# A change to a kernel

A Trainium2 kernel in raw Bass. Each change is traced through the code before it is run; then its result is given, and at the end why.

## The inputs

From the reference program:

~~~python
D_MODEL = 1024
BATCH = 1
SEQ = 512
DEPTH = 1
D_MIX = D_MODEL
D_A = D_MIX // 2
D_B = D_MIX - D_A
HEAD_DIM = 64
N_GROUPS_A = D_A // HEAD_DIM
N_GROUPS_B = D_B // HEAD_DIM
K_SHORT = 3
K_CONFORMER = 31
K_FFN = 3
D_FF = 2816
D_IN = 3 * D_A + 2 * D_B
RMS_EPS = 1e-6
LN_EPS = 1e-5
DEPTH_2 = 2
CHUNK = 64
N_MIXERS = 2
RET_HEADS = 4
RET_DK = D_MODEL // RET_HEADS
RET_DV = 2 * RET_DK
RET_QK = RET_HEADS * RET_DK
RET_VW = RET_HEADS * RET_DV
ROPE_BASE = 10000.0
ATT_HEADS = 16
ATT_DH = D_MODEL // ATT_HEADS
PAST_CHUNKS = 8
BAND_PAST = PAST_CHUNKS * CHUNK
BAND = (PAST_CHUNKS + 1) * CHUNK
MAX_REL = 256
REL_TABLE = MAX_REL + CHUNK
D_FF_2 = 4 * D_MODEL
EPS = 1e-6
_drawn_inputs = setup_inputs
def setup_inputs(seed=0):
    out = dict(first_inputs(seed))
    for name, value in second_inputs(seed + 1).items():
        if name != "x":
            out[name + "_2"] = value
    return out
def setup_inputs(seed=0):
    import zlib
    import numpy as np
    out = dict(_drawn_inputs(seed))
    spreads = {}
    factors = {'ln_b_b': 4.739,
     'ret_gn_g_2': 13.802,
     'att_rel_bias_2': 64.0,
     'mlp_norm_g_2': 4.615,
     'att_w_in_2': 3.485,
     'att_w_out_2': 3.43}
    for name, (base, spread) in spreads.items():
        noise = np.random.default_rng([zlib.crc32(name.encode()), seed]).standard_normal(out[name].shape)
        drawn = base * np.exp(spread * noise) if base else spread * noise
        out[name] = __import__('jax').numpy.asarray(drawn.astype(out[name].dtype))
    for name, factor in factors.items():
        out[name] = (out[name] * factor).astype(out[name].dtype)
    return out
~~~

## The kernel

This version passes the check below. Parts that the changes do not touch are left out, as marked.

~~~python
from contextlib import ExitStack
import concourse.bass as bass
from concourse import mybir
import numpy as np
F32 = mybir.dt.float32
F32R = mybir.dt.float32r
ALU = mybir.AluOpType
ACT = mybir.ActivationFunctionType
P = 128
SEQ = 512
D = 1024
KT = D // P
ST = SEQ // P
# ... lines 14 to 16 left out
TAPS = 31
# ... lines 18 to 20 left out
ATT_HEADS = 16
# ... lines 22 to 39 left out
FIRST_TAP = [0, 0, TENSOR_TAPS, TENSOR_TAPS]
# ... lines 41 to 53 left out
NATURAL = list(range(KT))
# ... lines 55 to 57 left out
class Count:
    def __init__(self):
        self.n, self.turn, self.per = 0, None, 0
    def value(self, off=0):
        return self.n + off if self.turn is None else self.turn * self.per + (self.n + off)
    def beyond(self, k):
        return self.turn is not None or self.n > k
class Counts:
# ... lines 66 to 68 left out
        self.block, self.unit = Count(), Count()
# ... lines 70 to 77 left out
    def now(self, sem):
        return self.of[sem].value()
    def own(self):
        return self.latest, self.of[self.latest].value()
    def repeat(self, turns, body):
        every = [*self.of.values(), self.block, self.unit]
        before = [x.n for x in every]
# ... lines 85 to 95 left out
def build(nc, phases, x_in, w_in, w_out, w_gate, w_up, w_down, ret_w_in, ret_w_out, att_w_in,
# ... lines 97 to 100 left out
    with ctx:
# ... lines 102 to 113 left out
        k_parts = sb("k_parts", [P, 4, SEQ], F32R)
        kh, kl = k_parts[:, 0:2, :], k_parts[:, 2:4, :]
# ... lines 116 to 125 left out
        with ExitStack() as early:
            work = early.enter_context(nc.sbuf_tensor("work", [P, 8448], F32))
            tap_w = early.enter_context(nc.sbuf_tensor("tap_w", [P, 4, 2, P], F32))
        sb("work_in_attention", [P, 7176])
        ko = sb("k_odd", [P, 4, SEQ], F32R)
        ps = ctx.enter_context(nc.psum_tensor("ps", [P, 8, SEQ], F32))
# ... lines 132 to 169 left out
        unit_done = sem("unit_done")
        unit_taken = sem("unit_taken")
        x_added = sem("x_added")
        x_ready = sem("x_ready")
        hid_ready = sem("hid_ready")
        hi_made = sem("hi_made")
# ... lines 176 to 188 left out
        dve_step = sem("dve_step")
# ... lines 190 to 209 left out
        k_copied = [sem(f"k_copied{t}") for t in range(2)]
        mix_copied = sem("mix_copied")
        mix_added = sem("mix_added")
        mix_ready = sem("mix_ready")
# ... lines 214 to 226 left out
        def _(sp):
            c = Counts(sp, sems)
            def load(matrix, k0, nk, c0, width):
                slot = c.block.n % 2
                if c.block.beyond(1):
                    sp.wait_ge(w_lo, 2 * c.block.value(-1))
# ... lines 233 to 293 left out
            for ready, n in enumerate(OUT_BY_SP):
                sp.wait_ge(out_ready, ready + 1)
# ... lines 296 to 313 left out
        def _(pe):
            c = Counts(pe, sems)
            banks = [4]
            def product(o, a, b, first, last):
                nc.tensor.matmul(o, a[0], b[0], start=first, stop=False, skip_group_check=True)
                nc.tensor.matmul(o, a[0], b[1], start=False, stop=False, skip_group_check=True)
                return nc.tensor.matmul(o, a[1], b[0], start=False, stop=last, skip_group_check=True)
            def weights(slot, width):
                return [t[:, slot, :].rearrange("p (k c) -> p k c", c=width) for t in (wh, wl)]
            def unit8(rhs, nk=KT, fresh=None, slot=None, half=None, ahead=1, between=None):
                slot = c.unit.n // 2 % 2 if slot is None else slot
                half = c.unit.n % 2 if half is None else half
                pe.wait_ge(w_lo, c.unit.value(ahead))
                others = banks[0] - 1 if fresh is None else fresh
                if c.unit.beyond(others):
                    pe.wait_ge(unit_taken, c.unit.value(-others))
                w = weights(slot, 256)
                for k in range(nk):
                    if between and k == nk // 2:
                        between()
                    a = [t[:, k, HALF * half:HALF * (half + 1)] for t in w]
# ... lines 335 to 344 stand in the diff
                        pe.wait_ge(ready, c.next(ready))
                    if last and (m, k) == (0, 3):
                        pe.wait_ge(*last)
                    f = half + 2 * m
                    a = [t[:, k, P * f:P * (f + 1)] for t in w]
                    bank = (2 * half if bank0 is None else bank0) + m
                    mm = product(ps[:, bank, :], a, [t[:, k0 + k, :] for t in rhs], k == 0, k == 3)
                mm.then_inc(unit_done, c.made(unit_done))
                c.unit.n += 1
            def unit_v(lhs):
                slot, half = c.unit.n // 2 % 2, c.unit.n % 2
                pe.wait_ge(w_lo, c.unit.value(2 - half))
                pe.wait_ge(unit_taken, c.unit.value(1 - banks[0]))
# ... lines 358 to 366 left out
            def unit_value(n):
                slot, half = c.unit.n // 2 % 2, c.unit.n % 2
                pe.wait_ge(w_lo, c.unit.value(2 - half))
                if n < 2:
                    pe.wait_ge(unit_taken, c.unit.value(n - 2))
# ... lines 372 to 389 left out
            def spread(parts=1, signal=stats_done, bank=5):
# ... lines 391 to 395 left out
                mm.then_inc(signal, c.made(signal))
# ... lines 397 to 409 left out
            X, H = (xh, xl), (hh, hl)
            def unit_pair(rhs, nk=KT, order=None, ready=None, fresh=False, across=False, between=None):
                order = order or list(range(nk))
                late = nk // 2
                for part in (order[:-late], order[-late:]):
                    for n in range(2):
# ... lines 416 to 418 left out
                        if first:
                            pe.wait_ge(w_lo, c.unit.value(1 + (2 * n if across else n)))
                            others = 1 if fresh else banks[0] - 1 - n
                            if c.unit.beyond(others):
                                pe.wait_ge(unit_taken, c.unit.value(-others))
                        slot, half = (c.unit.n // 2 + n) % 2 if across else c.unit.n // 2 % 2, 0 if across else n
                        w = weights(slot, 256)
                        for k in part:
                            if n == 0:
                                pe.wait_ge(ready, c.next(ready))
# ... lines 429 to 434 left out
            def first_units(order, double=False):
                unit_pair(X, order=order, ready=x_ready, fresh=True, between=lambda: stats(r_bc if double else None))
                unit8(X, between=spread)
                unit8(X)
            order = NATURAL
# ... lines 440 to 442 left out
            for f in phases:
                if f == "mix":
                    unit_pair(X, order=order, ready=x_ready, fresh=True)
                    unit8(X, between=stats)
                    unit8(X, between=spread)
                    for u in range(4, MIX_UNITS):
                        unit8(X)
                        for g in taps_after(u):
                            if g == 0:
                                pe.wait_ge(u_ready, 1)
                            pe.wait_ge(taps_made, c.next(taps_made))
                            for m in range(2):
                                mm = nc.tensor.matmul(ps[:, 6 + m, :], tap_w[:, g % 4, m, :], upad[:, 2 + m, g:g + SEQ],
# ... lines 456 to 462 stand in the diff
                                              skip_group_check=True)
                    mm.then_inc(stats_done, c.made(stats_done))
                    unit4(H, 0)
                    stats()
                    unit4(H, 0)
                    spread()
                    unit4(H, 0)
                    unit4(H, 4, ready=hid_ready)
                    for _ in range(3):
                        unit4(H, 4)
                    order = K4_ORDER
                if f == "ffn":
                    def chunk(i, tiles=8, first=False):
                        if first:
                            first_units(order)
                        for _ in range(4 if first else 0, 2 * tiles):
                            unit8(X)
                        unit_pair(H, tiles, ready=hid_ready)
                        for _ in range(6):
                            unit8(H, tiles)
# ... lines 483 to 485 left out
                    order = NATURAL
                if f == "ret":
                    def head(h, first=False):
# ... lines 489 to 498 left out
                        for j in range(ST):
                            n = SEQ - P * j
                            for t in range(2):
                                mm = product(ps[:, 4 + j, 0:n], [v[:, t, P * j:P * (j + 1)] for v in (kh, kl)],
# ... lines 503 to 505 left out
                        unit8(X, fresh=1)
                        pe.wait_ge(unit_taken, c.unit.value(-1))
# ... lines 508 to 518 left out
                        pe.wait_ge(o_copied, c.next(o_copied, 2))
                        pe.wait_ge(p_ready, c.next(p_ready, 4))
                        for j in range(4):
                            for i in range(ST):
                                mm = nc.tensor.transpose(ps[:, 4 + j, P * i:P * (i + 1)],
# ... lines 524 to 530 stand in the diff
                    c.repeat(RET_HEADS - 1, head)
                    order = K4_ORDER
                if f in ("mlp0", "mlp1"):
                    def chunk(i, first=False):
                        if first:
                            first_units(order)
                        for _ in range(4 if first else 0, 8):
                            unit8(X)
                        unit_pair(H, ready=hid_ready)
                        for _ in range(6):
                            unit8(H)
                    chunk(0, True)
                    c.repeat(MLP_CHUNKS - 1, chunk)
                    order = NATURAL
                if f == "att":
                    banks[0] = 2
                    def qk_unit(n, between=None):
# ... lines 548 to 558 stand in the diff
                        for i in SCORES:
                            bank, at = SCORES[i]
                            n = P * (i + 1)
                            if i == 0 and h:
                                pe.wait_ge(s_taken, ST * h)
# ... lines 564 to 571 left out
                    def turn(h):
                        pe.wait_ge(p_ready, c.next(p_ready))
                        for bank, at, n in TURNED:
                            if bank == SCORES[1][0] and h + 1 < ATT_HEADS:
# ... lines 576 to 584 left out
                    def mix(h):
# ... lines 586 to 588 left out
                        for j in range(ST):
                            n = SEQ - P * j
                            both = av[:, j, P * (h % 4):P * (h % 4 + 1)]
# ... lines 592 to 602 left out
                    pe.wait_ge(unit_taken, c.unit.n - 1)
# ... lines 604 to 608 left out
                    for h in range(1, ATT_HEADS):
# ... lines 610 to 620 left out
                        if last_group and s == 1:
                            scores(h + 1)
                            pe.wait_ge(mix_ready, 8)
                            unit4_narrow(s - 1)
                        else:
# ... lines 626 to 629 left out
                            if h + 1 < ATT_HEADS:
                                scores(h + 1)
                        if s == 1:
                            pe.wait_ge(unit_taken, v_units)
                        mix(h - 1)
                        turn(h)
                    unit4_narrow(3)
# ... lines 637 to 643 stand in the diff
            last_stats()
            keep_warm(WARM_LAST)
            spread(ST, r_spread)
            spread(0, r_spread, 6)
        @block.scalar
        def _(act):
# ... lines 650 to 657 left out
            def convert(n=1):
                for _ in range(n):
                    place = c.of[w_hi]
                    halves = place.n
                    if place.turn is None and halves >= 2 * n_blocks:
                        return
                    slot, half = halves // 2 % 2, halves % 2
                    act.wait_ge(w_landed[slot], place.value(-(halves % 4)) * 4 + 16)
# ... lines 666 to 668 left out
            def after_unit():
                act.wait_ge(unit_done, c.next(unit_done))
                c.unit.n += 1
                convert()
# ... lines 673 to 675 left out
            def hi_of(dst, src):
                act.wait_ge(to_hi, c.next(to_hi))
                nc.scalar.activation(dst, src, ACT.Copy).then_inc(hi_made, c.made(hi_made))
            def prep(d, place, kind, name, row):
                act.wait_ge(x_added, c.next(x_added))
                if kind == "norm":
                    nc.scalar.activation(xh[:, d, :], x[:, d, :], ACT.Copy, scale=prow(name, row + d)).then_inc(hi_made, c.made(hi_made))
                signal = last_square if kind == "final" and place == KT - 1 else curve_made
                nc.scalar.activation(squares[:, 2 * (place % 2), :], x[:, d, :], ACT.Square).then_inc(signal, c.made(signal))
                if kind == "norm":
                    return
                act.wait_ge(signal, c.now(signal))
                if kind == "final":
                    nc.scalar.activation(x[:, d, :], x[:, d, :], ACT.Copy, scale=prow(name, row + d)).then_inc(hi_made, c.made(hi_made))
                    return
                nc.scalar.activation(x[:, d, :], x[:, d, :], ACT.Copy, scale=prow("norm_final_g", d)).then_inc(act_step, c.made(act_step))
                act.wait_ge(act_step, c.now(act_step))
                nc.scalar.activation(xh[:, d, :], x[:, d, :], ACT.Copy, scale=prow(name, row + d)).then_inc(hi_made, c.made(hi_made))
# ... lines 694 to 708 stand in the diff
                act.wait_ge(unit_done, c.unit.value(1))
                u, half = c.unit.n, c.unit.n % 2
                for m in range(2):
                    s = 2 * half + m
                    last = nc.scalar.activation(dst[:, s, c0:c0 + 256], ps[:, u % banks[0], 256 * m:256 * (m + 1)],
                                                ACT.Copy, scale=rc[:, s:s + 1])
                last.then_inc(hi_made, c.made(hi_made))
            def spread_bias(n):
                q = P // BIAS_PIECES
                skewed = bass.AP(bias_rows.tensor, P - 1 - q * n, [[EXT, ATT_HEADS], [-1, q], [1, SEQ]])
# ... lines 719 to 739 left out
            for f in phases:
                nxt = next_prep(f)
                if f == "mix":
                    make_root()
                    for u in range(MIX_UNITS):
                        after_unit()
                        for g in taps_after(u + 1):
                            for m in range(2):
                                last = nc.scalar.activation(tap_w[:, g % 4, m, :], ident[:, :], ACT.Copy,
                                                            scale=prow("conv_b_w", 4 * g + 2 + m))
                            last.then_inc(taps_made, c.made(taps_made))
                        if u in (3, 7):
                            for t in range(2):
                                act.wait_ge(unit_taken, c.unit.value(t - 1))
                                nc.scalar.activation(gbuf[:, t, :], gbuf[:, t, :], ACT.Sigmoid).then_inc(curve_made, c.made(curve_made))
                        if u >= 16:
                            act.wait_ge(unit_taken, c.unit.value())
                            nc.scalar.activation(hh[:, u - 16, :], ybuf[:, u % 2, :], ACT.Copy).then_inc(hi_made, c.made(hi_made))
# ... lines 758 to 764 left out
                    for t in range(4):
# ... lines 766 to 768 left out
                        act.wait_ge(*c.own())
                        nc.scalar.activation(hh[:, 4 + t, :], cacc[:, t, :], ACT.Copy).then_inc(hi_made, c.made(hi_made))
# ... lines 771 to 798 left out
                if f == "ret":
                    def head(h, prepare=None):
# ... lines 801 to 806 left out
                        def v_unit(n):
                            act.wait_ge(unit_done, c.next(unit_done))
                            for s in (2 * n - 4, 2 * n - 3) if n >= 2 else ():
                                last = nc.scalar.activation(hh[:, 4 + s, :], ps[:, s, :], ACT.Copy, scale=rc[:, s:s + 1])
                            if n >= 2:
                                last.then_inc(hi_made, c.made(hi_made))
# ... lines 813 to 817 left out
                        for j in range(ST):
                            act.wait_ge(to_hi, c.next(to_hi))
                            cut = slice(BY_KEY[j], BY_KEY[j] + SEQ - P * j)
                            nc.scalar.activation(pth[:, cut], ptf[:, cut], ACT.Copy).then_inc(hi_made, c.made(hi_made))
# ... lines 822 to 830 left out
                        act.wait_ge(unit_taken, c.unit.value(0))
# ... lines 832 to 845 left out
                if f in ("mlp0", "mlp1"):
# ... lines 847 to 850 left out
                    def chunk(i, prepare=None, first=False):
                        for u in range(8):
                            for _ in range((2, 0, 1, 1, 1, 1, 1, 1)[u] if first else 1):
                                after_unit()
                            hi_of(hh[:, u, :], hval[:, u % 2, :])
                        out_units8(prepare)
# ... lines 857 to 861 left out
                if f == "att":
# ... lines 863 to 866 left out
                        c.unit.n += 1
                        convert((1, 0, 2, 1)[n])
                    def qk_hi(n, later=0):
                        act.wait_ge(unit_taken, c.unit.value(-later))
# ... lines 871 to 884 stand in the diff
                            s = 2 * n + m
                            each = ps[:, c.unit.n % banks[0], 256 * m:256 * (m + 1)].rearrange("p (h d) -> p h d", h=4)
                            last = nc.scalar.activation(av_part(s, 0), each, ACT.Copy, scale=rc[:, s:s + 1])
                        last.then_inc(hi_made, c.made(hi_made))
# ... lines 889 to 891 left out
                    def exps(h):
                        act.wait_ge(to_curve, c.next(to_curve))
                        for i in range(ST):
                            cut = slice(BY_QUERY[i], BY_QUERY[i] + P * (i + 1))
                            last = nc.scalar.activation(probs[:, h % 2, cut], probs[:, h % 2, cut], ACT.Exp,
                                                        bias=nmx[:, i:i + 1], accum_out=rs[:, i:i + 1])
                        last.then_inc(curve_made, c.made(curve_made))
                        if h + 4 < ATT_HEADS:
                            load_bias(h + 4)
                    def probs_hi():
                        for bank, at, n in TURNED:
                            act.wait_ge(turned, c.next(turned))
                            nc.scalar.activation(pth[:, at:at + n], ps[:, bank, 0:n], ACT.Copy).then_inc(hi_made, c.made(hi_made))
                    def mixed_copy(h):
                        act.wait_ge(mixed_done, c.next(mixed_done))
                        if h >= 2:
                            act.wait_ge(mix_ready, h - 1)
                        nc.scalar.activation(mixed[h % 2][64:P, :], ps[64:P, 7, :], ACT.Copy).then_inc(mix_copied, 1)
                    def mixed_hi(h):
                        rows = slice(64 * (h % 2), 64 * (h % 2) + 64)
                        act.wait_ge(mix_added, h + 1)
                        nc.scalar.activation(hh[rows, h // 2, :], mixed[h % 2][rows, :], ACT.Copy).then_inc(hi_made, c.made(hi_made))
                    qk_done(0)
                    qk_done(1)
                    qk_hi(0, 1)
# ... lines 917 to 929 stand in the diff
                    probs_hi()
                    for h in range(1, ATT_HEADS):
                        s, last_group = h % 4, h >= ATT_HEADS - 4
                        if s == 0:
                            qk_unit(3)
# ... lines 935 to 941 stand in the diff
                        if s == 1 and h > 1:
                            v_unit(1)
                        if last_group and s == 1:
                            exps(h + 1)
                            after_unit()
                            mixed_copy(h - 1)
                        else:
                            if last_group:
                                after_unit()
                            else:
                                qk_unit(s - 1)
                            mixed_copy(h - 1)
# ... lines 954 to 960 stand in the diff
                    mixed_copy(ATT_HEADS - 1)
                    mixed_hi(ATT_HEADS - 1)
                    banks[0] = 4
                    out_units4(nxt)
            make_root()
            act.wait_ge(hi_made, c.now(hi_made))
# ... lines 967 to 972 left out
        def _(dve):
# ... lines 974 to 978 left out
            def refine(signal=dve_step):
                dve.wait_ge(curve_made, c.next(curve_made))
                V.reciprocal(rc, root).then_inc(dve_step, c.made(dve_step))
                dve.wait_ge(dve_step, c.now(dve_step))
                V.tensor_tensor(t4, rc, rc, ALU.mult).then_inc(dve_step, c.made(dve_step))
                dve.wait_ge(dve_step, c.now(dve_step))
                V.tensor_tensor(t4, t4, ms, ALU.mult).then_inc(dve_step, c.made(dve_step))
                dve.wait_ge(dve_step, c.now(dve_step))
                V.tensor_scalar(t4, t4, -0.5, 1.5, ALU.mult, ALU.add).then_inc(dve_step, c.made(dve_step))
                dve.wait_ge(dve_step, c.now(dve_step))
                V.tensor_tensor(rc, rc, t4, ALU.mult).then_inc(signal, c.made(signal))
                dve.wait_ge(signal, c.now(signal))
# ... lines 991 to 1009 left out
            def factor():
                spread_factor()
                V.tensor_copy(r_bc[:, :], ps[:, 5, :]).then_inc(dve_step, c.made(dve_step))
                dve.wait_ge(dve_step, c.now(dve_step))
            def input_lo(d, name, row):
                dve.wait_ge(hi_made, c.next(hi_made))
                V.scalar_tensor_tensor(xl[:, d, :], x[:, d, :], prow(name, row + d), xh[:, d, :].bitcast(F32),
                                       ALU.mult, ALU.subtract).then_inc(x_ready, c.made(x_ready))
            def start_sums(prepare, signal):
# ... lines 1019 to 1046 stand in the diff
                    signal = x_added if prepare else unit_taken
                    V.tensor_tensor(x[:, d, :], x[:, d, :], bank(), ALU.add).then_inc(signal, c.made(signal))
                    if prepare:
                        finish_tile(NATURAL, d, prepare, unit_taken)
                    c.unit.n += 1
            def out_units4(prepare=None, between=None):
                for n, d in enumerate(K4_ORDER):
# ... lines 1054 to 1056 left out
                    ends = unit_taken if m else dve_step
                    signal = x_added if prepare else ends
                    V.tensor_tensor(x[:, d, :], x[:, d, :], ps[:, 2 * half + m, :], ALU.add).then_inc(signal, c.made(signal))
                    if prepare:
                        finish_tile(K4_ORDER, n, prepare, ends)
# ... lines 1062 to 1065 left out
            def scaled(dst, name=unit_taken, scale=None):
# ... lines 1067 to 1073 left out
            def hid_lo(k, src):
                dve.wait_ge(hi_made, c.next(hi_made))
                V.tensor_tensor(hl[:, k, :], src, hh[:, k, :].bitcast(F32), ALU.subtract).then_inc(hid_ready, c.made(hid_ready))
            dve.wait_ge(p_landed, 16)
            for d in range(KT):
                dve.wait_ge(x_landed[d * X_LOADS // KT], 16)
                input_lo(d, "norm_mix_g", 0)
                for k in ADDS_AFTER.get(d, ()):
                    dve.wait_ge(curve_made, c.next(curve_made, 2 if k == 1 else 1))
                    dve.wait_ge(*c.own())
                    so_far = x_squares[:, 0, :] if k == 1 else ssq[:, :]
                    signal = stats_in if k == KT - 1 else dve_step
                    V.tensor_tensor(ssq[:, :], so_far, x_squares[:, k, :], ALU.add).then_inc(signal, c.made(signal))
            dve.wait_ge(*c.own())
            dve.wait_ge(ext_landed, 16)
            V.tensor_copy(ext[:, 0:255], ext[:, 255:256].to_broadcast([ATT_HEADS, 255])).then_inc(dve_step, c.made(dve_step))
# ... lines 1090 to 1095 left out
            for f in phases:
                nxt = next_prep(f)
                if f == "mix":
                    factor()
                    conv_at = list(FIRST_TAP)
                    def conv(pair, taps):
                        for _ in range(taps):
                            for t in (2 * pair, 2 * pair + 1):
# ... lines 1104 to 1107 left out
                                first, last = k == FIRST_TAP[t], k == TAPS - 1
                                dve.wait_ge(dve_step, c.of[dve_step].n - (0 if first or last else 1))
                                src, w = upad[:, t, k:k + SEQ], prow("conv_b_w", 4 * k + t)
                                acc, total = ps[:, CONV_BANK[t], :], cacc[:, t, :]
                                if first:
                                    if t >= 2:
                                        dve.wait_ge(conv_done, c.now(conv_done))
# ... lines 1115 to 1117 left out
                                signal = conv_done if last and t < 2 else dve_step
                                V.scalar_tensor_tensor(total if last else acc, src, w, acc, ALU.mult, ALU.add).then_inc(
                                    signal, c.made(signal))
                                if last and t >= 2:
                                    if t == 2:
                                        dve.wait_ge(taps_done, c.next(taps_done))
                                    dve.wait_ge(dve_step, c.now(dve_step))
# ... lines 1125 to 1128 left out
                    for j in range(2):
# ... lines 1130 to 1137 left out
                        for t in range(2):
                            dve.wait_ge(curve_made, c.next(curve_made))
                            u = upad[:, 2 * j + t, PADC:PADC + SEQ]
                            signal = u_ready if (j, t) == (1, 1) else dve_step
                            V.tensor_tensor(u, u, gbuf[:, t, :], ALU.mult).then_inc(signal, c.made(signal))
                            dve.wait_ge(signal, c.now(signal))
                        if j:
                            V.tensor_tensor(r_sq, r_bc[:, :], r_bc[:, :], ALU.mult).then_inc(dve_step, c.made(dve_step))
                            dve.wait_ge(dve_step, c.now(dve_step))
                            conv_step(2)
                    for t in range(4):
                        dve.wait_ge(unit_done, c.next(unit_done))
                        V.tensor_tensor(apad[:, t, 1:1 + SEQ], bank(), r_sq, ALU.mult).then_inc(unit_taken, c.made(unit_taken))
                        c.unit.n += 1
                        conv_step(4)
                    for t in range(4):
                        dve.wait_ge(unit_done, c.next(unit_done))
                        a = apad[:, t, 1:1 + SEQ]
                        V.tensor_tensor(a, a, bank(), ALU.mult).then_inc(unit_taken, c.made(unit_taken))
                        dve.wait_ge(unit_taken, c.now(unit_taken))
# ... lines 1158 to 1160 left out
                    def filtered(t):
                        y = ybuf[:, t % 2, :]
                        if t >= 2:
                            dve.wait_ge(hid_ready, t - 1)
                        V.tensor_scalar(y, apad[:, t, 0:SEQ], prow("conv_a_w", t), None, ALU.mult).then_inc(dve_step, c.made(dve_step))
                        dve.wait_ge(dve_step, c.now(dve_step))
# ... lines 1167 to 1194 left out
                    def layer_norm(n):
                        if n == 0:
# ... lines 1197 to 1203 left out
                            for t in (2, 3):
                                dve.wait_ge(dve_step, c.now(dve_step))
                                dve.wait_ge(curve_made, c.next(curve_made))
                                signal = stats_in if t == 3 else dve_step
# ... lines 1208 to 1250 left out
                if f == "ret":
# ... lines 1252 to 1265 left out
                    def rope(hi, lo, take_r1=False):
# ... lines 1267 to 1283 left out
                        dve.wait_ge(*c.own())
                    def score_lo(j):
                        cut = slice(BY_KEY[j], BY_KEY[j] + SEQ - P * j)
                        dve.wait_ge(hi_made, c.next(hi_made))
                        V.tensor_tensor(ptl[:, cut], ptf[:, cut], pth[:, cut].bitcast(F32), ALU.subtract).then_inc(
                            pt_ready, c.made(pt_ready))
                    def head(h, prepare=None, first=False):
# ... lines 1291 to 1312 left out
                        for i in range(ST):
                            dve.wait_ge(o_copied, c.next(o_copied))
                            V.bn_stats(bn, o_sb[:, i, :]).then_inc(dve_step, c.made(dve_step))
                            dve.wait_ge(dve_step, c.now(dve_step))
                            V.bn_aggr(mv[:, i, :], bn).then_inc(dve_step, c.made(dve_step))
                            dve.wait_ge(dve_step, c.now(dve_step))
# ... lines 1319 to 1339 left out
                        if first:
                            for d in range(KT):
                                V.tensor_tensor(x[:, d, :], x[:, d, :], ssq[:, :], ALU.mult).then_inc(dve_step, c.made(dve_step))
                            dve.wait_ge(dve_step, c.now(dve_step))
                        out_units4(prepare)
                    rc2 = t4
                    def refine_root():
                        dve.wait_ge(curve_made, c.next(curve_made))
                        V.reciprocal(rc2, root).then_inc(dve_step, c.made(dve_step))
                        dve.wait_ge(dve_step, c.now(dve_step))
                        V.tensor_tensor(ms2, rc2, rc2, ALU.mult).then_inc(dve_step, c.made(dve_step))
                        dve.wait_ge(dve_step, c.now(dve_step))
                        V.tensor_tensor(ms2, ms2, ms, ALU.mult).then_inc(dve_step, c.made(dve_step))
                        dve.wait_ge(dve_step, c.now(dve_step))
                        V.tensor_scalar(ms2, ms2, -0.5, 1.5, ALU.mult, ALU.add).then_inc(dve_step, c.made(dve_step))
                        dve.wait_ge(dve_step, c.now(dve_step))
                        V.tensor_tensor(rc2, rc2, ms2, ALU.mult).then_inc(dve_step, c.made(dve_step))
                        dve.wait_ge(dve_step, c.now(dve_step))
                    def v_unit(n):
                        dve.wait_ge(unit_done, c.next(unit_done))
                        dve.wait_ge(hi_made, c.next(hi_made))
                        for s in (2 * n - 4, 2 * n - 3):
                            i = V.scalar_tensor_tensor(hl[:, 4 + s, :], ps[:, s, :], rc[:, s:s + 1], hh[:, 4 + s, :].bitcast(F32),
                                                       ALU.mult, ALU.subtract)
                            if s % 2:
                                i.then_inc(unit_taken, c.made(unit_taken, 3 if n == 2 else 1))
# ... lines 1366 to 1372 left out
                if f in ("mlp0", "mlp1"):
                    if f == "mlp0" and "att" in phases:
                        V.memset(bias[0:64, :, 448:512], MASKED).then_inc(dve_step, c.made(dve_step))
                    def chunk(i, prepare=None):
                        for u in range(8):
                            dve.wait_ge(unit_done, c.next(unit_done))
                            h = hval[:, u % 2, :]
                            dve.wait_ge(*c.own())
                            V.scalar_tensor_tensor(h, bank(), 0.0, r_bc[:, :], ALU.max, ALU.mult).then_inc(unit_taken, c.made(unit_taken))
                            dve.wait_ge(unit_taken, c.now(unit_taken))
# ... lines 1383 to 1387 left out
                        out_units8(prepare)
# ... lines 1389 to 1391 left out
                if f == "att":
                    banks[0] = 2
                    factor()
                    def value_lo():
                        dve.wait_ge(unit_done, c.next(unit_done))
                        dve.wait_ge(hi_made, c.next(hi_made))
                        half = c.unit.n % 2
                        for m in range(2):
                            s = 2 * half + m
                            signal = unit_taken if m else dve_step
                            each = bank()[:, 256 * m:256 * (m + 1)].rearrange("p (h d) -> p h d", h=4)
                            V.scalar_tensor_tensor(av_part(s, 1), each, rc[:, s:s + 1], av_part(s, 0).bitcast(F32),
                                                   ALU.mult, ALU.subtract).then_inc(signal, c.made(signal))
# ... lines 1405 to 1413 stand in the diff
                        else:
                            pairs = ((low, kl[low, t, :], kh[low, t, :]), (high, ko[high, 2 + t, :], ko[high, t, :]))
                        for rows, lo, hi in pairs:
                            signal = qk_ready if rows is high else dve_step
                            V.tensor_tensor(lo, hval[rows, n % 2, :], hi.bitcast(F32), ALU.subtract).then_inc(signal, c.made(signal))
                    def maxima(h):
# ... lines 1420 to 1428 left out
                        dve.wait_ge(*c.own())
                        V.tensor_scalar(nmx, mx, -1.0, None, ALU.mult).then_inc(to_curve, c.made(to_curve))
                    def normalise(h):
                        dve.wait_ge(curve_made, c.next(curve_made))
                        V.reciprocal(rinv, rs).then_inc(dve_step, c.made(dve_step))
                        dve.wait_ge(dve_step, c.now(dve_step))
                        for i in range(ST):
                            cut = slice(BY_QUERY[i], BY_QUERY[i] + P * (i + 1))
                            signal = p_ready if i == ST - 1 else dve_step
                            V.tensor_scalar(probs[:, h % 2, cut], probs[:, h % 2, cut], rinv[:, i:i + 1], None, ALU.mult).then_inc(signal, c.made(signal))
                    def probs_lo():
                        for bk, at, n in TURNED:
                            dve.wait_ge(hi_made, c.next(hi_made))
                            cut = slice(at, at + n)
                            V.tensor_tensor(ptl[:, cut], ps[:, bk, 0:n], pth[:, cut].bitcast(F32), ALU.subtract).then_inc(pt_ready, c.made(pt_ready))
                    def mixed_add(h):
                        rows = slice(64 * (h % 2), 64 * (h % 2) + 64)
                        dve.wait_ge(mix_copied, h + 1)
                        V.tensor_tensor(mixed[h % 2][rows, :], ps[0:64, 7, :], mixed[h % 2][64:P, :], ALU.add).then_inc(mix_added, 1)
                    def mixed_lo(h):
                        rows = slice(64 * (h % 2), 64 * (h % 2) + 64)
                        dve.wait_ge(hi_made, c.next(hi_made))
                        dve.wait_ge(mix_added, h + 1)
                        V.tensor_tensor(hl[rows, h // 2, :], mixed[h % 2][rows, :], hh[rows, h // 2, :].bitcast(F32),
                                             ALU.subtract).then_inc(mix_ready, 1)
                    def out_narrow(n):
                        dve.wait_ge(unit_done, c.next(unit_done))
                        for m in range(2):
                            d = K4_ORDER[2 * n + m]
                            signal = unit_taken if m else dve_step
# ... lines 1459 to 1467 stand in the diff
                    normalise(0)
                    maxima(1)
                    value_lo()
                    normalise(1)
                    probs_lo()
                    for h in range(1, ATT_HEADS):
                        s, last_group = h % 4, h >= ATT_HEADS - 4
                        if s == 0:
                            qk_taken(3)
                            maxima(h + 1)
                            qk_lo(3)
# ... lines 1479 to 1511 left out
            dve.wait_ge(hi_made, c.next(hi_made, KT))
# ... lines 1513 to 1554 left out
~~~

## The check

Each version is built for the chip and then run in the instruction-level simulator with its race detector on. The run must end, and the outputs must be finite and agree with the reference within bounds. A version can fail by a data race, a semaphore race, a deadlock, NaN or inf, wrong values, a read of memory that it has not written, or a refusal by the build. The simulator fills memory that was never written with NaN and refuses most reads of bytes that still belong to an earlier tile.

## Change 1, to the kernel above

~~~diff
--- before.py
+++ after.py
@@ -335,10 +335,10 @@
                     mm = product(ps[:, c.unit.n % banks[0], :], a, [t[:, k, :] for t in rhs], k == 0, k == nk - 1)
                 mm.then_inc(unit_done, c.made(unit_done))
                 c.unit.n += 1
-            def unit4(rhs, k0, ready=None, fresh=False, bank0=None, last=None):
+            def unit4(rhs, k0, ready=None, fresh=1, bank0=None, last=None):
                 slot, half = c.unit.n // 2 % 2, c.unit.n % 2
                 pe.wait_ge(w_lo, c.unit.value(1))
-                pe.wait_ge(unit_taken, c.unit.value(0 if fresh else -1))
+                pe.wait_ge(unit_taken, c.unit.value(-fresh))
                 w = weights(slot, 512)
                 for m, k in [(m, k) for tiles in ((0, 1, 2), (3,)) for m in range(2) for k in tiles]:
                     if ready and m == 0:
@@ -456,7 +456,7 @@
                                                       start=g == 0, stop=g == TENSOR_TAPS - 1, skip_group_check=True)
                             if g == TENSOR_TAPS - 1:
                                 mm.then_inc(taps_done, c.made(taps_done))
-                    unit4(H, 0, ready=hid_ready, fresh=True)
+                    unit4(H, 0, ready=hid_ready, fresh=2)
                     pe.wait_ge(conv_done, c.next(conv_done, 4))
                     for t in range(4):
                         mm = nc.tensor.matmul(ps[:, 5, :], ones[:, :], cacc[:, t, :], start=t == 0, stop=t == 3,
@@ -524,7 +524,7 @@
                                                          o_sb[:, i, P * j:P * (j + 1)], ident[:, :])
                             mm.then_inc(turned, c.made(turned))
                         unit8(X)
-                        unit4(H, 0, ready=hid_ready, fresh=True)
+                        unit4(H, 0, ready=hid_ready, fresh=2)
                         for _ in range(3):
                             unit4(H, 0)
                     head(0, True)
@@ -548,11 +548,11 @@
                         slot0 = (c.unit.n - n) // 2 % 2
                         unit8(X, slot=(slot0 + n % 2) % 2, half=n // 2, ahead=(1, 2, 0, 1)[n], between=between)
                     def unit4_narrow(n):
-                        unit4(H, 0, fresh=True, bank0=0)
+                        unit4(H, 0, fresh=0, bank0=0)
                     def scores(h):
                         if h % 2 == 0:
                             pe.wait_ge(qk_ready, c.next(qk_ready, 2))
-                            pe.wait_ge(k_copied[h % 4 // 2], 32 * (h // 4 + 1))
+                            pe.wait_ge(k_copied[h % 4 // 2], 64 * (h // 4 + 1))
                         t = h % 4 // 2
                         q = (qh, ql)[h % 2][:, t, :]
                         k_hi, k_lo = (ko[:, t, :], ko[:, 2 + t, :]) if h % 2 else (kh[:, t, :], kl[:, t, :])
@@ -637,7 +637,7 @@
                     mix(ATT_HEADS - 1)
                     banks[0] = 4
                     pe.wait_ge(mix_ready, ATT_HEADS - 2)
-                    unit4(H, 4, fresh=True, last=(mix_ready, ATT_HEADS))
+                    unit4(H, 4, fresh=0, last=(mix_ready, ATT_HEADS))
                     for _ in range(3):
                         unit4(H, 4)
                     order = K4_ORDER
@@ -694,15 +694,18 @@
                 nc.scalar.activation(squares[:, 2 * (place % 2) + 1, :], x[:, d, :], ACT.Square).then_inc(curve_made, c.made(curve_made))
             def out_units8(prepare=None):
                 for d in range(KT):
+                    if d < KT - 1:
+                        after_unit()
                     if prepare:
                         prep(d, d, *prepare)
-                    after_unit()
+                after_unit()
             def out_units4(prepare=None):
                 for n, d in enumerate(K4_ORDER):
+                    if n % 2 == 0 and n < KT - 2:
+                        after_unit()
                     if prepare:
                         prep(d, n, *prepare)
-                    if n % 2:
-                        after_unit()
+                after_unit()
             def taken():
                 act.wait_ge(unit_taken, c.unit.value(1))
             def value_hi(dst, c0):
@@ -871,14 +874,19 @@
                         even, odd = ((qh, ql), (kh, ko))[n % 2]
                         nc.scalar.activation(even[0:64, n // 2, :], hval[0:64, n % 2, :], ACT.Copy)
                         nc.scalar.activation(odd[64:P, n // 2, :], hval[64:P, n % 2, :], ACT.Copy).then_inc(hi_made, c.made(hi_made))
-                    def copy_k(t):
+                    def copy_k_hi(t):
+                        act.wait_ge(hi_made, c.now(hi_made))
+                        for a, b in ((kh[0:64, t, :], kh[64:P, t, :]), (ko[64:P, t, :], ko[0:64, t, :])):
+                            act.dma_start(b.bitcast(F32), a.bitcast(F32)).then_inc(k_copied[t], 16)
+                    def copy_k_lo(t):
                         act.wait_ge(qk_ready, c.next(qk_ready, 2))
-                        both = slice(t, t + 3, 2)
-                        for a, b in ((k_parts[0:64, both, :], k_parts[64:P, both, :]), (ko[64:P, both, :], ko[0:64, both, :])):
+                        for a, b in ((kl[0:64, t, :], kl[64:P, t, :]), (ko[64:P, 2 + t, :], ko[0:64, 2 + t, :])):
                             act.dma_start(b.bitcast(F32), a.bitcast(F32)).then_inc(k_copied[t], 16)
                     def qk_unit(n):
                         qk_hi(n, -1)
                         qk_done(n)
+                        if n % 2:
+                            copy_k_hi(n // 2)
                     def v_unit(n):
                         act.wait_ge(unit_done, c.next(unit_done))
                         for m in range(2):
@@ -917,13 +925,15 @@
                     c.of[qk_ready].n = qk_before_att
                     qk_done(2)
                     qk_hi(1, 1)
+                    copy_k_hi(0)
                     qk_hi(2)
                     qk_done(3)
-                    copy_k(0)
+                    copy_k_lo(0)
                     qk_hi(3)
+                    copy_k_hi(1)
                     c.of[turned].n = turned_before_att
                     v_unit(0)
-                    copy_k(1)
+                    copy_k_lo(1)
                     exps(0)
                     v_unit(1)
                     exps(1)
@@ -935,7 +945,7 @@
                             mixed_copy(h - 1)
                             v_unit(0)
                             exps(h + 1)
-                            copy_k(1)
+                            copy_k_lo(1)
                             probs_hi()
                             mixed_hi(h - 1)
                             continue
@@ -954,7 +964,7 @@
                             if h + 1 < ATT_HEADS:
                                 exps(h + 1)
                             if s == 2 and not last_group:
-                                copy_k(0)
+                                copy_k_lo(0)
                         probs_hi()
                         mixed_hi(h - 1)
                     after_unit()
@@ -1019,28 +1029,32 @@
                 if prepare[0] == "double":
                     V.memset(r_bc[:, :], 0.0).then_inc(dve_step, c.made(dve_step))
                 V.memset(ssq[:, :], 0.0).then_inc(signal, c.made(signal))
-            def next_input(d, place, prepare, signal, last):
-                kind, name, row = prepare
+            def sum_squares(place, prepare, signal, last):
                 def add_squares(total, which, signal):
                     dve.wait_ge(curve_made, c.next(curve_made))
                     dve.wait_ge(*c.own())
                     V.tensor_tensor(total[:, :], total[:, :], squares[:, 2 * (place % 2) + which, :], ALU.add).then_inc(
                         signal, c.made(signal))
-                if kind == "double":
+                if prepare[0] == "double":
                     add_squares(ssq, 0, signal)
-                    input_lo(d, name, row)
                     add_squares(r_bc, 1, stats_in if last else dve_step)
                 else:
                     add_squares(ssq, 0, stats_in if last else signal)
-                    if kind == "norm":
-                        input_lo(d, name, row)
+            def next_lo(d, prepare):
+                if prepare[0] != "final":
+                    input_lo(d, *prepare[1:])
             def finish_tile(order, n, prepare, signal):
+                final = prepare[0] == "final"
                 if n == 0:
                     start_sums(prepare, signal)
                 else:
-                    next_input(order[n - 1], n - 1, prepare, signal, prepare[0] == "final" and n == KT - 1)
-                if n == KT - 1 and prepare[0] != "final":
-                    next_input(order[n], n, prepare, dve_step, True)
+                    next_lo(order[n - 1], prepare)
+                if n == KT - 1:
+                    next_lo(order[n], prepare)
+                if n:
+                    sum_squares(n - 1, prepare, signal, final and n == KT - 1)
+                if n == KT - 1 and not final:
+                    sum_squares(n, prepare, dve_step, True)
             def out_units8(prepare=None):
                 for d in range(KT):
                     dve.wait_ge(unit_done, c.next(unit_done))
@@ -1405,9 +1419,9 @@
                         c.unit.n += 1
                     def qk_taken(n):
                         scaled(hval[:, n % 2, :], scale=0.125 if n % 2 == 0 else 1.0)
-                    def qk_lo(n):
+                    def qk_lo(n, later=0):
                         dve.wait_ge(hi_made, c.next(hi_made))
-                        dve.wait_ge(unit_taken, c.now(unit_taken))
+                        dve.wait_ge(unit_taken, c.now(unit_taken) - later)
                         t, low, high = n // 2, slice(0, 64), slice(64, P)
                         if n % 2 == 0:
                             pairs = ((low, qh[high, t, :], qh[low, t, :]), (high, ql[low, t, :], ql[high, t, :]))
@@ -1459,9 +1473,16 @@
                             V.tensor_tensor(x[:, d, :], x[:, d, :], ps[:, m, :], ALU.add).then_inc(signal, c.made(signal))
                         c.unit.n += 1
                     banks[0] = 4
-                    for n in range(4):
-                        qk_taken(n)
-                        qk_lo(n)
+                    qk_taken(0)
+                    qk_taken(1)
+                    qk_lo(0, 1)
+                    dve.wait_ge(*c.own())
+                    qk_taken(2)
+                    qk_lo(1, 1)
+                    dve.wait_ge(*c.own())
+                    qk_taken(3)
+                    qk_lo(2, 1)
+                    qk_lo(3)
                     banks[0] = 2
                     value_lo()
                     maxima(0)
~~~

### Trace

1. Hunks in order.
 - PE `unit4`: `fresh` becomes a count, wait is `c.unit.value(-fresh)`; banks `2*half+m`.
 - mix and ret: first `unit4` goes from `value(0)` to `value(-2)`.
 - PE att: `unit4_narrow` and the `unit4` with `last=` use `fresh=0`; the `k_copied` target goes from 32 to 64 per group.
 - ACT `out_units8`/`out_units4`: `after_unit` moves before `prep`, except the last.
 - ACT att: `copy_k` splits into `copy_k_hi` (`kh`, `ko[:, t]`) and `copy_k_lo` (`kl`, `ko[:, 2+t]`), placed separately.
 - DVE `next_input` splits into `sum_squares` and `next_lo`; `finish_tile` is reordered (`ssq`, `r_bc`, `xl`, `squares`, `x_ready`, `stats_in`).
 - DVE `qk_lo` gains `later`; the four-unit opening of att is software-pipelined over `hval[:, 0:2]`.

2. `unit4` values. Old default False gave -1, and new default 1 gives -1. Old True gave 0; the narrow att calls and the one with `last=` pass 0. Only mix and ret change.

3. mix, first `unit4`. ACT's `hh[:, u - 16, :]` for four tiles means 20 units, so n=20, half=0, banks 0 and 1. Their last users are unit8 16 (16%4=0) and 17. The wait is `unit_taken >= 18`, which means units 16 and 17 are taken. Units 18 and 19 may still be read by DVE, but in banks 2 and 3. The next `unit4`, n=21, half=1, writes banks 2 and 3 and waits for 20. n=22 writes 0 and 1 again and waits for 21, so unit 20 is taken. The operand `hh` is still gated tile by tile by `ready`. Exact fit, no bank shared.

4. ret. A phase starts at a multiple of 4 (mix 20+8=28; ffn chunks 24, or 12+8 for six tiles). A head has 4 q/k, 4 v, 4 gate and 4 out units, so the first `unit4` is at 12 of 16, half 0, banks 0 and 1. Gate units 8 and 9 held these; the wait for 10 covers both. Unit 13 writes banks 2 and 3 and waits for 12. The placement of the o product is in lines left out, but `p_ready` is waited for before the transposes, which precede this unit on PE.

5. ACT `out_units8`. Calls to `after_unit`: d=0..6 give 7, and one at the end, 8 as before. Question: can the wait for `unit_done` of unit d, now before `prep(d)`, close a cycle? PE unit d needs the bank of unit d-4 taken. DVE signals that in `sum_squares(d-5)`, which needs `prep(d-5)`, already issued. For d=6 that is prep(1). No cycle.

6. ACT `out_units4`. `after_unit` at n=0, 2, 4 and at the end: 4, as before. At n=4 it waits for the third unit, which waits for the first to be taken. That signal comes at `finish_tile` n=1 from `sum_squares(0)`, needing prep(0); preps 0 to 3 are issued. The conversion still follows its own unit's `unit_done`, so no weight half is overwritten sooner than PE's last read. `prep` does not use `c.unit.n`.

7. `finish_tile`, counts. n=0: `start_sums` with `signal`. n=1..6: `next_lo(n-1)`, `sum_squares(n-1)`. n=7: `next_lo(6)`, `next_lo(7)`, `sum_squares(6)`, then `sum_squares(7, dve_step, True)` when not final. Each tile gets one lo and one sum; `stats_in` comes once. For final, `next_lo` does nothing and n=7 gives `stats_in` on tile 6, as `next_input` did.

8. "double" order. ACT issues square (`curve_made`), scaled `x` (`act_step`), `xh` (`hi_made`), second square (`curve_made`). DVE now waits for `hi_made` first, then two `curve_made`, each through `c.next`; values stay matched. `x` is already scaled when `input_lo` reads it, since `xh` came after it. At n=7 `next_lo(7)` needs prep(7), which waits only for x_added of tile 7, already issued. No cycle.

9. `squares` reuse. prep(n+1) overwrites slot (n+1)%2, read by `sum_squares(n-1)`. That sum is in `finish_tile(n)`, before the add that signals x_added for n+1; VectorE's queue is strict FIFO, and `c.own()` waits stand before each sum. For n=7: slot 1 was read by `sum_squares(5)` in `finish_tile(6)`. Before a sum, `own()` is now `x_ready`, a later instruction than the last `ssq` write. The accumulation chain therefore stays ordered.

10. DVE opening of att, N = units before. taken(0), taken(1) fill `hval` 0 and 1. `qk_lo(0, 1)` waits N+2-1=N+1: unit 0 written. `own()` is `qk_ready`. taken(2) overwrites `hval` 0: its ACT reader qk_hi(0) is covered by the `hi_made` wait in `qk_lo(0)`, its DVE readers by `own()`. `qk_lo(1, 1)` waits N+2; taken(3) overwrites `hval` 1 after `own()` and the second `hi_made`. `qk_lo(2, 1)` waits N+3; `qk_lo(3)` waits N+4. All exact.

11. ACT beside it: qk_hi(0,1) waits N+1, qk_hi(1,1) N+2, qk_hi(2) N+3, qk_hi(3) N+4. Could it lock? taken(2) needs qk_hi(0); taken(3) needs qk_hi(1); `copy_k_lo(0)` needs qk_lo(0) and (1), both before taken(3) on DVE. `copy_k_hi` waits only for ACT's own `hi_made`. The chain advances. The first lines of `qk_done` are left out.

12. Copies. `k_parts[:, t]` is `kh[:, t]`, and `k_parts[:, t+2]` is `kl[:, t]`; `ko` likewise t and 2+t. Hi plus lo cover the old `both`, with equal [64, 512] shapes. `hi_made` at `c.now` is on the second activation, whose earlier partner completes first on ACT's FIFO. DVE's lo writes touch `kl` and `ko[:, 2+t]`, which the hi DMA does not.

13. `k_copied`: two hi and two lo DMAs of 16 make 64. t=0 groups: opening, h=2, 6, 10 (`qk_unit(1)` and `copy_k_lo(0)`). t=1: opening, h=4, 8, 12 (`qk_unit(3)`, `copy_k_lo(1)`). Heads 4 and 6 wait for 128; head 14 waits for 256. Could the next group's early hi increments fill a wait? PE passes the wait for head 0 before it issues unit `qk_unit(1)` at h=2, and the hi copy follows that unit through `unit_done` and `unit_taken`. The same holds for t=1: head 2's wait is issued at h=1, its hi copy at h=4.

14. Overwrite of `kh[64:P, t]` and `ko[0:64, t]` now before lo. For t=0 the last readers are scores(1), issued at h=0 or the opening; PE's unit at h=2 comes later and matmuls complete in order. For t=1 scores(3) is at h=2, the unit at h=4. The previous hi DMA was itself waited for by PE in the 64. Closed.

15. Forecast. No fault was found. The riskiest access is the hi DMA into `kh[64:P, t]` ahead of the lo part, closed by qk_hi's `act.wait_ge(unit_taken, ...)` behind PE's scores, with the `64 * (h // 4 + 1)` wait for its consumer. The tightest numeric one is `fresh=2`, which matches banks 0 and 1. The version is expected to pass, with a small remainder for lines left out.

Verdict before the run: it passes the check (chance of passing: 88 in 100).

### Result

The version passed the check. It also gave the right result on a Trainium2 chip.

## Why change 1 passed

A near version failed with a data race:

~~~text
RaceCondition: Single-core race (core 0)
WRITE(work) without proper synchronization with prior op READ(work) which is DVE instruction #913, but this WRITE is only synchronized with DVE instructions through #911.
Prior Instruction I-13013 : DVE TensorTensor wait:S[unit_taken]>=225 out=[dt.float32r@q_hi_set+65536:[[1024, 64], [1, 512]]] in=[dt.float32@work_set+6148:[[8448, 64], [1, 512]], dt.float32@q_hi_set:[[1024, 64], [1, 512]]] op=AluOpType.subtract  update:S[dve_step]++1
[cut]
~~~

From that version to this one:

~~~diff
--- before.py
+++ after.py
@@ -1477,6 +1477,8 @@
                     qk_taken(1)
                     qk_lo(0, 1)
+                    dve.wait_ge(*c.own())
                     qk_taken(2)
                     qk_lo(1, 1)
+                    dve.wait_ge(*c.own())
                     qk_taken(3)
                     qk_lo(2, 1)
~~~

The change is easiest to break where DVE refills `hval`. In the old loop, each `qk_lo(n)` waited for the newest `unit_taken`, from `qk_taken(n)`. That also put the reads of `qk_lo(n-1)` behind it before `qk_taken(n+1)` reused their slot. With `qk_lo(0, 1)` the wait is one lower, so it covers only `qk_taken(0)`. `qk_taken(2)` then writes slot 0 straight after the two subtractions that read it. `qk_taken(3)` does the same to slot 1 after `qk_lo(1, 1)`.

In this version `dve.wait_ge(*c.own())` stands before each refill. It waits for the `qk_ready` increment of the later subtraction, and the earlier one precedes it in DVE's strict FIFO.

The near version differs only by these two waits. Its message names as the prior read DVE #913, I-13013, a subtraction over 64 partitions that reads `work_set+6148` and `q_hi_set`, waits for `unit_taken` 225 and increments `dve_step`. That fits the `low` pair of `qk_lo(0, 1)`, with N = 224. The write, likely `qk_taken(2)`, was synchronised only through #911. The rule that DVE's program order alone does not count as synchronisation between a read and a later write comes from the message. The near version on a chip is not run, and neither is the first wait alone without the second.

The trace in hindsight. The forecast was right. Step 10 decided it: it set `own()` against the refill of both `hval` slots, with waits N+1, N+2, N+3 and N+4, all correct. Step 15 ranked the hi DMA and `fresh=2` as riskiest, not these two waits.

Step 8 is false in "waits only for x_added of tile 7": in the "double" path `prep` also waits for ACT's own `curve_made` and `act_step`. Step 9 is false in "Before a sum, own() is now x_ready": that holds for neither a "final" tile, where it is `x_added`, nor the second sum of "double", nor the last `sum_squares(7, ...)`; in these last two it is the previous sum's signal. Neither affects the outcome.

Steps 3, 4 and 11 rested partly on left-out lines; the passing runs support them.

To carry over. When a same-engine loop over a two-slot buffer is pipelined and its wait lowered by one, check which wait now covers the last read of a slot before its refill. The old wait for the newest write may have been the one that ordered it.
